# A change to a kernel

A Trainium2 kernel in Tile for eight cores. Each change is traced through the code before it is run; then its result is given, and at the end why.

## The inputs

From the reference program:

~~~python
D_MODEL = 2048
BATCH = 1
SEQ = 256
DEPTH = 1
PLE_DIM = 256
EPS = 1e-6
GM_CHUNK = 128
GM_GROUP_DIM = 128
GM_GROUPS = D_MODEL // 256
GM_WIDTH = GM_GROUPS * GM_GROUP_DIM
DN_HEAD_DIM = 128
DN_HEADS = D_MODEL // DN_HEAD_DIM
DN_WIDTH = DN_HEADS * DN_HEAD_DIM
DN_CONV = 4
DN_CHUNK = 64
D_FF = ((-(-(8 * D_MODEL) // 3) + 255) // 256) * 256
IN_SIZES = (2 * GM_WIDTH, 3 * DN_WIDTH, DN_WIDTH, DN_HEADS, DN_HEADS, 2 * D_MODEL)
IN_WIDTH = sum(IN_SIZES)
IN_SPLIT_POINTS = tuple(int(c) for c in np.cumsum(IN_SIZES)[:-1])
kernel_name = "hybrid_gmlp_gated_deltanet_block"
~~~

The reference program's inputs, by name, type and shape, before any split over the cores:

~~~text
x: bfloat16 [1, 256, 2048]
p: bfloat16 [1, 1, 256, 256]
norm_mix: bfloat16 [1, 2048]
w_in: bfloat16 [1, 2048, 14368]
gm_v_norm: bfloat16 [1, 1024]
gm_w_s: bfloat16 [1, 8, 128, 128]
gm_b_s: bfloat16 [1, 8, 128]
dn_conv_w: bfloat16 [1, 4, 6144]
dn_a_log: bfloat16 [1, 16]
dn_dt_bias: bfloat16 [1, 16]
dn_out_norm: bfloat16 [1, 128]
w_branch_a: bfloat16 [1, 1024, 2048]
w_branch_b: bfloat16 [1, 2048, 2048]
w_out: bfloat16 [1, 2048, 2048]
norm_ffn: bfloat16 [1, 2048]
w_gate_up: bfloat16 [1, 2048, 11264]
w_down: bfloat16 [1, 5632, 2048]
ple_norm: bfloat16 [1, 2048]
w_ple_gate: bfloat16 [1, 2048, 2048]
w_ple_proj: bfloat16 [1, 256, 2048]
norm_final: bfloat16 [2048]
~~~

## The kernel

This version passes the check below. Parts that the changes do not touch are left out, as marked.

~~~python
import numpy as np
import ml_dtypes
from concourse import mybir
import concourse.bass as bass
F16 = mybir.dt.float16
F32 = mybir.dt.float32
BF = mybir.dt.bfloat16
ACT = mybir.ActivationFunctionType
ALU = mybir.AluOpType
EPS = 1e-6
ALL = ("core_a", "core_b", "hbm")
GROUPS = [list(range(8))]
DFF = 5632
FC = DFF // 8
def input_shard_spec():
    return {
        "gm_v_norm": (None, ALL),
        "gm_w_s": (None, ALL, None, None),
        "gm_b_s": (None, ALL, None),
        "dn_a_log": (None, ALL),
        "dn_dt_bias": (None, ALL),
        "w_branch_a": (None, None, ALL),
# ... lines 23 to 44 left out
def kernel(tc, ins, outs):
# ... lines 46 to 49 left out
    V, S, G, T = nc.vector, nc.scalar, nc.gpsimd, nc.tensor
# ... lines 51 to 55 left out
    with es:
        P = es.enter_context(tc.sbuf_pool(name="main", bufs=1))
        W2 = es.enter_context(tc.sbuf_pool(name="work2", bufs=2))
        MM = es.enter_context(tc.psum_pool(name="mm", bufs=2))
        DN = es.enter_context(tc.psum_pool(name="dn", bufs=5))
        TP = es.enter_context(tc.psum_pool(name="tp", bufs=1))
        WR = es.enter_context(tc.sbuf_pool(name="ring", bufs=10))
# ... lines 63 to 65 left out
        PA = stage_a.__enter__()
        def ring(shape, dt, name):
            return WR.tile(shape, dt, name=name, tag="w")
        def x8(shape, dt, name):
            return X8.tile(shape, dt, name=name, tag="x")
        def y4(shape, dt, name):
            return Y4.tile(shape, dt, name=name, tag="y")
        def mm_ps(name):
            return MM.tile([128, 512], F32, name=name, tag="mm")
        def dn_ps(name, shape, dt=F32):
            return DN.tile(shape, dt, name=name, tag="dn")
        def tp_ps(name, shape, dt=F16):
            return TP.tile(shape, dt, name=name, tag="tp")
# ... lines 79 to 81 left out
        prma = PA.tile([16, 128], BF, name="prma")
# ... lines 83 to 87 left out
        prmc = PA.tile([24, 128], BF, name="prmc")
        prmb = PA.tile([6, 128], BF, name="prmb")
        bulk = []
        def load(dst, src, throttle=False):
            ins_ = nc.sync.dma_start(out=dst, in_=src)
            if throttle:
                tc.add_manual_dep(
                    ins_.ins, bulk[-3].ins.name,
                    mybir.DependencyInfo(mybir.DependencyClass.Sync, mybir.DependencyReason.DATA),
                    reason="bulk loads in flight",
                )
            bulk.append(ins_)
        def wcols(name, base, n, split=2, between=()):
            t = ring([128, 16, n], BF, name)
            step = 16 // split
            between = list(between)
            for k in range(0, 16, step):
                load(t[:, k : k + step, :], w_in[:, k : k + step, bass.ds(pid * n + base, n)])
                if between:
                    small(*between.pop(0))
            return t
        def small(dst, src):
            nc.sync.dma_start(out=dst, in_=src)
        cw = ins["dn_conv_w"][0].rearrange("j (s f) -> (j s) f", s=3)
        cw_h = [(prmc[h * 12 : h * 12 + 12, :], cw[:, bass.ds(pid * 256 + h * 128, 128)]) for h in range(2)]
        alog = PA.tile([128, 2], BF, name="alog")
        dtb = PA.tile([128, 2], BF, name="dtb")
        wk = wcols("wk", 4096, 256, 4, [*cw_h, (dtb[:], ins["dn_dt_bias"][0:1, :].to_broadcast([128, 2])), (alog[:], ins["dn_a_log"][0:1, :].to_broadcast([128, 2]))])
        wba = PA.tile([128, 16, 32], BF, name="wba")
        load(wba[:], w_in[:, :, 10240:10272])
        c32 = P.tile([128, 256], F32, name="c32")
        load(c32[:], c32_d[:])
        c16 = P.tile([128, 7 * 128], F16, name="c16")
# ... lines 121 to 129 left out
        ws_sb = PA.tile([128, 128], BF, name="ws_sb")
        small(ws_sb[:], ins["gm_w_s"][0, 0])
        bs_bc = PA.tile([128, 128], BF, name="bs_bc")
# ... lines 133 to 147 left out
        FCH = [(0, 256), (256, 256), (512, 192)]
        wgu = {}
        for f0, fn, kn in ((0, 256, 8), (256, 448, 4)):
# ... lines 151 to 165 left out
            if f0 == 0:
                x_own = P.tile([128, 2, 256], BF, name="x_own")
                load(x_own[:], x_d[:, :, bass.ds(pid * 256, 256)])
                pT_in = P.tile([128, 2, 256], BF, name="p_sb")
                load(pT_in[:], ins["p"][0, 0].rearrange("(t p) d -> p t d", p=128))
                wpp = P.tile([128, 2, 256], BF, name="w_pp")
                load(wpp[:], ins["w_ple_proj"][0].rearrange("(k p) n -> p k n", p=128))
                gfin = P.tile([128, 256], BF, name="gfin")
# ... lines 174 to 179 left out
        wsrc = P.tile([128, 512], BF, name="wsrc")
# ... lines 181 to 184 left out
        idb = P.tile([128, 128], BF, name="idb")
        make_identity(nc, idb[:])
        idh = P.tile([128, 128], F16, name="idh")
        idh_op = V.tensor_copy(idh[:], idb[:])
        onesb = P.tile([128, 128], BF, name="onesb")
        V.memset(onesb[:], 1.0)
        mhalf = P.tile([128, 16], F32, name="mhalf")
        V.memset(mhalf[:], -0.5)
        ones32 = P.tile([128, 16], F32, name="ones32")
        V.memset(ones32[:], 1.0)
        eul = P.tile([128, 2], F32, name="eul")
        V.memset(eul[:], float(np.e))
        r2048 = P.tile([128, 4], F32, name="r2048")
        V.memset(r2048[:], 1.0 / 2048)
        tl0 = P.tile([128, 1], F32, name="tl0")
        S.activation(tl0[:], mhalf[:, 0:1], ACT.Softplus)
        def bc(ap, n):
            return ap.to_broadcast([128, n])
        def rstd(ss, n, d, name, scale=1.0):
            t = W2.tile([128, n], F32, name="rs_t", tag=f"rs_t{n}")
            q = 1.0 / (scale * scale)
            V.tensor_scalar(out=t[:], in0=ss, scalar1=q / d, scalar2=q * EPS, op0=ALU.mult, op1=ALU.add)
            r = P.tile([128, n], F32, name=name)
            G.tensor_tensor(out=r[:], in0=t[:], in1=mhalf[:, :n], op=ALU.pow)
            return r
        vn = PA.tile([128, 2, 4, 128], F16, name="vn")
        V.memset(vn[:], 0.0)
        qdz = PA.tile([128, 2, 2, 2, 128], F16, name="qdz")
        V.memset(qdz[:], 0.0)
        g_mix = P.tile([128, 16], F32, name="g_mix")
# ... lines 215 to 217 left out
        act6 = PA.tile([128, 6, 256], F16, name="act6")
        xj = act6[:].rearrange("p a b -> p (a b)").bitcast(BF)
        hT = x8([128, 16, 256], F16, "hT")
        def after(inst, other, reason="activation table groups"):
            tc.add_manual_dep(
                inst.ins, other.ins.name,
                mybir.DependencyInfo(mybir.DependencyClass.NoSync, mybir.DependencyReason.DATA),
                reason=reason,
            )
        xss = [W2.tile([128, 2], F32, name="xss", tag="xss") for t in range(2)]
        xr, xj_ops = [], []
        for t in range(2):
            for c in range(2):
                sq_op = S.activation(xj[:, 0:1024], x_sb[:, t, c * 1024 : c * 1024 + 1024], ACT.Square, accum_out=xss[t][:, c : c + 1])
            st = W2.tile([128, 1], F32, name="xst", tag="xst")
            xjk = W2.tile([128, 2], F32, name="xjk", tag="xjk")
# ... lines 234 to 236 left out
            r = P.tile([128, 1], F32, name=f"xr{t}")
# ... lines 238 to 242 left out
                ps = dn_ps("xT", [128, 4, 128], BF)
# ... lines 244 to 266 left out
        sq = PA.tile([128, 4, 256], BF, name="sq")
# ... lines 268 to 273 left out
        rbc = P.tile([128, 256], F32, name="rbc")
        S.copy(rbc[:], prb[:].rearrange("p t i -> p (t i)"))
        def proj_fm(w, c0, n=256):
            ps = mm_ps("pfm")
            for k in range(16):
                T.matmul(ps[:, :n], lhsT=w[:, k, c0 : c0 + 128], rhs=hT[:, k, :], start=(k == 0), stop=(k == 15))
            return ps
        run = {}
        def open_run(dsts, n):
            run["with"] = tc.collective(replica_groups=GROUPS, shared_outs=dsts, sems=n)
            run["cc"] = run["with"].__enter__()
            run["sems"] = list(run["cc"].sems)
        def close_run():
            run["with"].__exit__(None, None, None)
        def allgather(dst, src, pattern, **how):
            sem = run["sems"].pop(0)
            inc = run["cc"].remote_dma_broadcast_einops(dst, src, remote_sem=sem, **(how or {"repeat": pattern}))
            run["cc"].wait_inc(sem, inc, acquire=[dst])
        def alltoall(dst, src, pattern):
            allgather(dst, src, None, rearrange=pattern)
        ya_all = y4([128, 8, 256], F16, "ya_all")
        yb_all = [y4([128, 8, 2, 128], F16, f"yb_all{t}") for t in range(2)]
        vss_all = P.tile([128, 8, 2], F32, name="vss_all")
# ... lines 297 to 300 left out
        x1s_all = [P.tile([128, 8, 1], F32, name=f"x1s_all{t}") for t in range(2)]
# ... lines 302 to 305 left out
        cwb = P.tile([128, 24], BF, name="cwb")
# ... lines 307 to 309 left out
        prmT = P.tile([128, 30], F32, name="prmT")
# ... lines 311 to 314 left out
        g_dno = P.tile([128, 1], F32, name="g_dno")
        V.tensor_scalar(out=g_dno[:], in0=prmT[:, 29:30], scalar1=0.5, scalar2=None, op0=ALU.mult)
        diag = PA.tile([128, 24, 128], BF, name="diag")
        pre = PA.tile([128, 6, 260], F16, name="pre")
        V.memset(pre[:, :, 0:3], 0.0)
        def conv_diag(sidx):
            dv = diag[:].rearrange("p (g s) f -> p s g f", s=3)[:, sidx]
            cv = cwb[:].rearrange("p (g s) -> p s g", s=3)[:, sidx]
            op = (V if sidx == 1 else G).tensor_tensor(
                out=dv, in0=idb[:].unsqueeze(1).to_broadcast([128, 8, 128]), in1=cv.unsqueeze(2).to_broadcast([128, 8, 128]), op=ALU.mult
            )
            if sidx != 1:
                after(op, ea_op, "decays first")
            return op
        def conv_in(sidx, h, w):
            ti = sidx * 2 + h
            ps = proj_fm(w, h * 128)
            V.tensor_tensor(out=pre[:, ti, 3:259], in0=ps[:, :256], in1=rbc[:], op=ALU.mult)
        def conv(sidx, h):
# ... lines 334 to 340 left out
            th = W2.tile([128, 256], F32, name="cth", tag="cth")
# ... lines 342 to 352 left out
        sm = lambda name: PA.tile([128, 2, 2], F32, name=name)
# ... lines 354 to 363 left out
        ea = PA.tile([128, 2], F32, name="ea")
# ... lines 365 to 375 left out
        g3 = PA.tile([128, 3, 4], BF, name="g3")
        gr = PA.tile([128, 4], F32, name="gr")
        V.tensor_copy(g3[:, 0, :], ggf)
        V.tensor_tensor(out=gr[:], in0=ggf, in1=g3[:, 0, :], op=ALU.subtract)
        V.tensor_copy(g3[:, 1, :], gr[:])
        V.tensor_tensor(out=g3[:, 2, :], in0=gr[:], in1=g3[:, 1, :], op=ALU.subtract)
# ... lines 382 to 388 left out
        gcs = PA.tile([128, 8], F32, name="gcs")
        V.tensor_copy(gcs[:], pg[:])
        dec = PA.tile([128, 4, 128], F32, name="dec")
        for a in range(4):
            S.activation(dec[:, a, :], growp[:, a, :], ACT.Abs, scale=-1.0, bias=gcs[:, a : a + 1])
        dec_exp = S.activation(dec[:], dec[:], ACT.Exp, scale=-1.0)
        tb = sm("tb")
        after(S.activation(tb[:], bb[:], ACT.Tanh, scale=0.5), first_sp)
        beta = PA.tile([128, 4], F32, name="beta")
        V.tensor_scalar(out=beta[:], in0=tb[:].rearrange("p t h -> p (t h)"), scalar1=1.0, scalar2=0.5, op0=ALU.add, op1=ALU.mult)
        bhalf = PA.tile([128, 4], F32, name="bhalf")
        V.tensor_scalar(out=bhalf[:], in0=beta[:], scalar1=0.5, scalar2=None, op0=ALU.mult)
        def l2(s):
            pn = dn_ps("pn", [128, 2, 2])
            for t in range(2):
                for h in range(2):
                    T.matmul(pn[:, t, h : h + 1], lhsT=sq[:, 2 * s + h, t * 128 : (t + 1) * 128], rhs=onesb[:, 0:1], start=True, stop=True)
            nt = PA.tile([128, 4], F32, name=f"nt{s}")
            scale = 128.0 if s == 0 else 1.0
            V.tensor_scalar(out=nt[:], in0=pn[:].rearrange("p t h -> p (t h)"), scalar1=4.0 * EPS, scalar2=scale, op0=ALU.add, op1=ALU.mult)
            return nt
        kbg = PA.tile([128, 4, 128], F16, name="kbg")
        ktl = PA.tile([128, 4, 128], F16, name="ktl")
        vb = PA.tile([128, 4, 128], F16, name="vb")
        M = PA.tile([128, 4, 128], F16, name="M")
        Y = PA.tile([128, 4, 128], F16, name="Y")
        Ml = [PA.tile([128, 4, 128], F16, name=f"Ml{l}") for l in range(5)]
        qkT = PA.tile([128, 4, 128], F16, name="qkT")
        X = [PA.tile([128, 4, 128], F16, name=f"X{i}") for i in range(2)]
        Xt = [PA.tile([128, 4, 128], F16, name=f"Xt{i}") for i in range(2)]
        W1 = PA.tile([128, 4, 128], F16, name="W1")
        nwT = PA.tile([128, 4, 128], F16, name="nwT")
        Sst = [PA.tile([128, 2, 128], F16, name=f"Sst{i}") for i in range(2)]
        on = PA.tile([128, 4, 128], F16, name="on")
        yb = [P.tile([128, 2, 128], F16, name=f"yb{t}") for t in range(2)]
        nk = l2(1)
        rc = PA.tile([128, 4], F32, name="rc")
        V.reciprocal(rc[:], nk[:])
        bn = PA.tile([128, 4], F32, name="bn")
        V.tensor_mul(bn[:], beta[:], rc[:])
        pms = []
        for t in range(2):
            sl = slice(t * 128, (t + 1) * 128)
            pm = dn_ps("pm", [128, 2, 128])
            for h in range(2):
                T.matmul(pm[:, h, :], lhsT=act6[:, 2 + h, sl], rhs=act6[:, 2 + h, sl], start=True, stop=True)
            pms.append(pm)
        for t in range(2):
            a2 = slice(2 * t, 2 * t + 2)
            mb = lambda m: m.unsqueeze(1).to_broadcast([128, 2, 128])
            for h in range(2):
                a = 2 * t + h
# ... lines 441 to 443 left out
            V.tensor_tensor(out=Y[:, a2, :], in0=M[:, a2, :], in1=mb(m_lvl[0]), op=ALU.mult)
            ptm = dn_ps("ptm", [128, 2, 128])
            for h in range(2):
                T.matmul(ptm[:, h, :], lhsT=idh[:], rhs=idh[:], start=True, stop=False)
                T.matmul(ptm[:, h, :], lhsT=Y[:, 2 * t + h, :], rhs=idh[:], start=False, stop=True)
            S.copy(Xt[0][:, a2, :], ptm[:])
            V.tensor_tensor(out=Ml[0][:, a2, :], in0=M[:, a2, :], in1=mb(m_lvl[1]), op=ALU.mult)
            x0_op = V.tensor_tensor(out=X[0][:, a2, :], in0=Y[:, a2, :], in1=mb(idh[:]), op=ALU.add)
        for l in range(1, 5):
            e = V if l < 2 else G
            ml_op = e.tensor_tensor(out=Ml[l][:], in0=M[:], in1=m_lvl[l + 1].unsqueeze(1).to_broadcast([128, 4, 128]), op=ALU.mult)
        def inv_level(l):
            xc, xtc, xn, xtn = X[l % 2], Xt[l % 2], X[1 - l % 2], Xt[1 - l % 2]
            for t in range(2):
                a2 = slice(2 * t, 2 * t + 2)
                pw = dn_ps("pw", [128, 2, 128])
                for h in range(2):
                    a = 2 * t + h
                    T.matmul(pw[:, h, :], lhsT=Ml[l][:, a, :], rhs=xtc[:, a, :], start=True, stop=True)
                    S.copy(W1[:, a, :], pw[:, h, :])
                px = dn_ps("px", [128, 2, 128])
                for h in range(2):
                    a = 2 * t + h
                    T.matmul(px[:, h, :], lhsT=xc[:, a, :], rhs=W1[:, a, :], start=True, stop=True)
                    V.tensor_tensor(out=xtn[:, a, :], in0=px[:, h, :], in1=xtc[:, a, :], op=ALU.add)
                if l < 4:
                    px1 = dn_ps("px1", [128, 2, 128])
                    for h in range(2):
                        a = 2 * t + h
                        T.matmul(px1[:, h, :], lhsT=idh[:], rhs=xc[:, a, :], start=True, stop=False)
                        T.matmul(px1[:, h, :], lhsT=W1[:, a, :], rhs=xc[:, a, :], start=False, stop=True)
                    S.copy(xn[:, a2, :], px1[:])
        conv_diag(0)
        conv_diag(2)
# ... lines 478 to 492 left out
        decq = PA.tile([128, 4, 128], F32, name="decq")
        G.tensor_tensor(out=decq[:], in0=dec[:], in1=m_incl.unsqueeze(1).to_broadcast([128, 4, 128]), op=ALU.mult)
        egc = PA.tile([128, 4], F32, name="egc")
        S.activation(egc[:], gcs[:, 0:4], ACT.Exp)
        etl = PA.tile([128, 4], F32, name="etl")
        V.tensor_sub(etl[:], gcs[:, 4:8], gcs[:, 0:4])
        S.activation(etl[:], etl[:], ACT.Exp)
        egrow = PA.tile([128, 4, 128], F32, name="egrow")
        last_exp = S.activation(egrow[:], growp[:], ACT.Exp)
        egl = PA.tile([128, 4], F32, name="egl")
        V.tensor_copy(egl[:, 0:2], egrow[:, 0:2, 127])
        V.tensor_copy(egl[:, 2:4], egrow[:, 2:4, 63])
        kgs = PA.tile([128, 4], F32, name="kgs")
        V.scalar_tensor_tensor(out=kgs[:], in0=egc[:], scalar=-1.0, in1=bn[:], op0=ALU.mult, op1=ALU.mult)
        vbs = PA.tile([128, 4], F32, name="vbs")
        G.tensor_tensor(out=vbs[:], in0=nk[:], in1=mhalf[:, :4], op=ALU.pow)
        after(V.tensor_mul(vbs[:], vbs[:], bhalf[:]), x0_op, "system first")
        nq = l2(0)
        nqe = PA.tile([128, 4], F32, name="nqe")
        V.tensor_scalar(out=nqe[:], in0=nq[:], scalar1=EPS, scalar2=None, op0=ALU.mult)
# ... lines 513 to 519 left out
        zs = PA.tile([128, 2, 256], F16, name="zs")
        for t in range(2):
            sl = slice(t * 128, (t + 1) * 128)
            a2 = slice(2 * t, 2 * t + 2)
            ptk = tp_ps("ptk", [128, 4, 128])
            for h in range(2):
                T.transpose(ptk[:, h, :], act6[:, 2 + h, sl], idh[:])
                T.transpose(ptk[:, 2 + h, :], act6[:, 4 + h, sl], idh[:])
            for h in range(2):
                a = 2 * t + h
                V.tensor_scalar(out=kbg[:, a, :], in0=ptk[:, h, :], scalar1=kgs[:, a : a + 1], scalar2=None, op0=ALU.mult)
                V.tensor_scalar(out=vb[:, a, :], in0=ptk[:, 2 + h, :], scalar1=vbs[:, a : a + 1], scalar2=None, op0=ALU.mult)
                S.activation(ktl[:, a, :], ptk[:, h, :], ACT.Copy, scale=etl[:, a : a + 1])
            pqk = dn_ps("pqk", [128, 2, 128])
            for h in range(2):
                T.matmul(pqk[:, h, :], lhsT=act6[:, 2 + h, sl], rhs=act6[:, h, sl], start=True, stop=True)
            V.tensor_tensor(out=qkT[:, a2, :], in0=pqk[:], in1=decq[:, a2, :], op=ALU.mult)
            pwt = dn_ps("pwt", [128, 2, 128])
            for h in range(2):
                T.matmul(pwt[:, h, :], lhsT=kbg[:, 2 * t + h, :], rhs=Ti[2 * t + h], start=True, stop=True)
            S.copy(nwT[:, a2, :], pwt[:])
        chains = {}
        def chain(inst, key):
            if key in chains:
                after(inst, chains[key], "accumulation group order")
            chains[key] = inst
        def closed(inst, key):
            tc.add_manual_dep(
                inst.ins, chains[key].ins.name,
                mybir.DependencyInfo(mybir.DependencyClass.Sync, mybir.DependencyReason.DATA),
                reason="accumulation group closed",
            )
        pvs, pos, oss_, ptos = {}, {}, {}, {}
        first = lambda n: n == 0
        def scan_u(n):
            t = n // 2
            pvs[n] = dn_ps("pv", [128, 2, 128])
            for h in range(2):
                a = 2 * t + h
                chain(T.matmul(pvs[n][:, h, :], lhsT=Ti[a], rhs=vb[:, a, :], start=h == 0, stop=first(n) and h == 1), ("pv", n))
        def scan_v(n):
            t, c = n // 2, n % 2
            r = slice(c * 64, c * 64 + 64)
            for h in range(2):
                if not first(n):
                    chain(T.matmul(pvs[n][:, h, :], lhsT=nwT[:, 2 * t + h, :], rhs=Sst[n % 2][:, h, :], start=False, stop=h == 1), ("pv", n))
            closed(S.copy(vn[r, c, 2 * t : 2 * t + 2, :], pvs[n][r, :, :]), ("pv", n))
        egi = PA.tile([128, 2, 2, 128], F16, name="egi")
        after(
            G.tensor_tensor(
                out=egi[:].rearrange("p n h i -> p (n h) i"), in0=idh[:].unsqueeze(1).to_broadcast([128, 4, 128]),
                in1=egl[:].unsqueeze(2).to_broadcast([128, 4, 128]), op=ALU.mult,
            ),
            ml_op, "levels first",
        )
        psns = {}
        def scan_e(n):
            psns[n] = dn_ps("psn", [128, 2, 128])
            for h in range(2):
                chain(T.matmul(psns[n][:, h, :], lhsT=egi[:, n - 1, h, :], rhs=Sst[n % 2][:, h, :], start=h == 0, stop=False), ("psn", n))
        def scan_s(n):
            t, c = n // 2, n % 2
            if first(n):
                psns[n] = dn_ps("psn", [128, 2, 128])
            for h in range(2):
                a = 2 * t + h
                chain(
                    T.matmul(psns[n][:, h, :], lhsT=ktl[:, a, :], rhs=vn[:, c, a, :], start=first(n) and h == 0, stop=h == 1),
                    ("psn", n),
                )
            closed(V.tensor_copy(Sst[1 - n % 2][:], psns[n][:]), ("psn", n))
        def scan_o(n):
            t, c = n // 2, n % 2
            if c == 0:
                pos[t] = dn_ps("po", [128, 2, 128])
            for h in range(2):
                a = 2 * t + h
                chain(T.matmul(pos[t][:, h, :], lhsT=qkT[:, a, :], rhs=vn[:, c, a, :], start=c == 0 and h == 0, stop=False), ("po", t))
                if not first(n):
                    chain(
                        T.matmul(pos[t][:, h, :], lhsT=qdz[:, h, t, c, :], rhs=Sst[n % 2][:, h, :], start=False, stop=c == 1 and h == 1),
                        ("po", t),
                    )
        def out_stats(t):
            oss = W2.tile([128, 2], F32, name="oss", tag="oss")
            jk = W2.tile([128, 2, 128], BF, name="ojunk", tag="ojunk")
            for h in range(2):
                closed(S.activation(jk[:, h, :], pos[t][:, h, :], ACT.Square, accum_out=oss[:, h : h + 1]), ("po", t))
            V.scalar_tensor_tensor(out=oss[:], in0=oss[:], scalar=1.0 / 128, in1=nqe[:, 2 * t : 2 * t + 2], op0=ALU.mult, op1=ALU.add)
            oss_[t] = P.tile([128, 2], F32, name=f"ro{t}")
            G.tensor_tensor(out=oss_[t][:], in0=oss[:], in1=mhalf[:, :2], op=ALU.pow)
        def out_norm(t):
            ro = oss_[t]
            S.activation(on[:, 2 * t, :], pos[t][:, 0, :], ACT.Copy, scale=ro[:, 0:1])
            V.tensor_scalar(out=on[:, 2 * t + 1, :], in0=pos[t][:, 1, :], scalar1=ro[:, 1:2], scalar2=None, op0=ALU.mult)
        def out_send(t):
            sl = slice(t * 128, (t + 1) * 128)
            pto = tp_ps("pto", [128, 2, 128])
            for h in range(2):
                T.transpose(pto[:, h, :], on[:, 2 * t + h, :], idh[:])
            V.scalar_tensor_tensor(
                out=yb[t][:], in0=pto[:], scalar=g_dno[:, 0:1], in1=zs[:, :, sl], op0=ALU.mult, op1=ALU.mult
            )
            allgather(yb_all[t][:], yb[t][:], "R p h f -> S p R h f")
        gv = PA.tile([128, 2, 128], F32, name="gv")
        vss = P.tile([128, 2], F32, name="vss")
        for t in range(2):
            ps = mm_ps("pgv")
            for k in range(16):
                T.matmul(ps[:, :128], lhsT=hT[:, k, t * 128 : (t + 1) * 128], rhs=wgm[:, k, 0:128], start=(k == 0), stop=(k == 15))
            gi_ = S.activation(gv[:, t, :], ps[:, :128], ACT.Gelu, scale=xr[t][:, 0:1])
            after(gi_, last_exp)
            jk = W2.tile([128, 128], BF, name="gjunk", tag="gjunk")
            S.activation(jk[:], gv[:, t, :], ACT.Square, accum_out=vss[:, t : t + 1])
        allgather(vss_all[:], vss[:], "R p f -> S p R f")
        uT = PA.tile([128, 256], F32, name="uT")
        ps = proj_fm(wgm, 128)
        V.tensor_tensor(out=uT[:], in0=ps[:, :256], in1=rbc[:], op=ALU.mult)
        last_gelu = S.activation(uT[:], uT[:], ACT.Gelu)
        after(last_gelu, gi_)
        wst = PA.tile([128, 128], BF, name="wst")
        psw = tp_ps("psw", [128, 128], BF)
        T.transpose(psw[:], ws_sb[:], idb[:])
        causal = PA.tile([128, 128], BF, name="causal")
        V.memset(causal[:], 1.0)
        G.affine_select(out=causal[:], in_=causal[:], pattern=[[1, 128]], compare_op=ALU.is_ge, fill=0.0, base=0, channel_multiplier=-1)
        V.tensor_tensor(out=wst[:], in0=psw[:], in1=causal[:], op=ALU.mult)
        rvs = {}
        def gate_stats():
            vst = P.tile([128, 2], F32, name="vst")
            V.tensor_reduce(out=vst[:], in_=vss_all[:].rearrange("p r t -> p t r"), axis=mybir.AxisListType.X, op=ALU.add)
            rvs[0] = rstd(vst[:], 2, 1024, "rv")
        def gate_norm():
            rvs[1] = PA.tile([128, 2, 128], F16, name="vnorm")
            for t in range(2):
                V.tensor_scalar(out=rvs[1][:, t, :], in0=gv[:, t, :], scalar1=rvs[0][:, t : t + 1], scalar2=None, op0=ALU.mult)
        def gate_mix():
            psv = dn_ps("psv", [128, 2, 128])
            for t in range(2):
                T.matmul(psv[:, t, :], lhsT=rvs[1][:, t, :], rhs=wst[:], start=True, stop=True)
            ya = P.tile([128, 256], F16, name="ya")
            yat = PA.tile([128, 2, 128], F32, name="yat")
            V.scalar_tensor_tensor(
                out=yat[:], in0=psv[:], scalar=g_gmv, in1=bs_bc[:].unsqueeze(1).to_broadcast([128, 2, 128]),
                op0=ALU.mult, op1=ALU.add,
            )
            V.tensor_tensor(out=ya[:], in0=yat[:].rearrange("p t i -> p (t i)"), in1=uT[:], op=ALU.mult)
            allgather(ya_all[:], ya[:], "R p f -> S p R f")
        fillers = []
        waiting = []
        def flush():
            while waiting:
                waiting.pop(0)()
        def queue_proj(w, c0, t, evac):
            box = {}
            def step(k):
                if k == 0:
                    if len(waiting) > 1:
                        flush()
                    box["ps"] = mm_ps("pfill")
                T.matmul(
                    box["ps"][:, :128], lhsT=w[:, k, c0 : c0 + 128], rhs=hT[:, k, t * 128 : (t + 1) * 128],
                    start=(k == 0), stop=(k == 15),
                )
                if k == 15:
                    waiting.append(lambda: evac(box["ps"]))
            for k in range(16):
                fillers.append((step, k))
        def fill(n):
            for _ in range(min(n, len(fillers))):
                f, k = fillers.pop(0)
                f(k)
        def z_evac(h, t):
            def evac(ps):
                th = W2.tile([128, 128], F32, name="zth", tag="zth")
                zr = W2.tile([128, 256], F32, name="zr", tag="cth")[:, 0:128]
                V.tensor_tensor(out=zr, in0=ps[:, :128], in1=rbc[:, t * 128 : (t + 1) * 128], op=ALU.mult)
                S.activation(th[:], zr, ACT.Tanh, scale=0.5)
                V.scalar_tensor_tensor(
                    out=zs[:, h, t * 128 : (t + 1) * 128], in0=th[:], scalar=1.0, in1=zr, op0=ALU.add, op1=ALU.mult
                )
            return evac
        gates = P.tile([128, 4, 256], F32, name="gates")
        def gate_evac(gi, t):
            def evac(ps):
                g_ = gates[:, gi, t * 128 : (t + 1) * 128]
                V.tensor_tensor(out=g_, in0=ps[:, :128], in1=rbc[:, t * 128 : (t + 1) * 128], op=ALU.mult)
                S.activation(g_, g_, ACT.Tanh, scale=0.5)
            return evac
        for t in range(2):
            for h in range(2):
                queue_proj(wz, h * 128, t, z_evac(h, t))
        for t in range(2):
            for gi in range(4):
                queue_proj(wga if gi < 2 else wgb, (gi % 2) * 128, t, gate_evac(gi, t))
        ET = mybir.EngineType
        order = tc.manual_schedule(engines={ET.PE, ET.Activation, ET.DVE, ET.Pool})
        order.__enter__()
        scan_u(0)
        scan_u(1)
        scan_v(0)
        fill(8)
        scan_s(0)
        scan_o(0)
        fill(9)
        scan_v(1)
        flush()
        scan_e(1)
        fill(8)
        scan_s(1)
        flush()
        gate_stats()
        scan_o(1)
        out_stats(0)
        scan_u(2)
        scan_u(3)
        fill(6)
        scan_v(2)
        flush()
        scan_e(2)
        fill(8)
        scan_s(2)
        out_norm(0)
        flush()
        scan_o(2)
        fill(7)
        scan_v(3)
        gate_norm()
        flush()
        out_send(0)
        fill(10)
        gate_mix()
        scan_o(3)
        out_stats(1)
        flush()
        fill(16)
        flush()
        xT = P.tile([128, 2, 256], BF, name="xT_own")
        xgT = P.tile([128, 2, 256], F32, name="xgT")
        gsc = P.tile([128, 4], F32, name="gsc")
        gh = P.tile([128, 2], F32, name="gh")
        def x_prep():
            px = dn_ps("pxo", [128, 2, 256], BF)
            for m in range(2):
                for t in range(2):
                    T.transpose(px[:, m, t * 128 : (t + 1) * 128], x_own[:, t, m * 128 : (m + 1) * 128], idb[:])
            V.tensor_copy(xT[:], px[:])
            V.tensor_tensor(out=xgT[:], in0=px[:], in1=gsc[:, 0:2].unsqueeze(2).to_broadcast([128, 2, 256]), op=ALU.mult)
        pT = P.tile([128, 2, 256], BF, name="pT")
        pph = P.tile([128, 2, 256], F16, name="pph")
        def p_tr():
            pst = dn_ps("pst", [128, 2, 256], BF)
            for t in range(2):
                for k in range(2):
                    T.transpose(pst[:, k, t * 128 : (t + 1) * 128], pT_in[:, t, k * 128 : (k + 1) * 128], idb[:])
            V.tensor_copy(pT[:], pst[:])
        def p_proj():
            ps = mm_ps("pph_ps")
            for t in range(2):
                for k in range(2):
                    T.matmul(ps[:, t * 256 : (t + 1) * 256], lhsT=pT[:, k, t * 128 : (t + 1) * 128], rhs=wpp[:, k, :], start=(k == 0), stop=(k == 1))
            S.mul(pph[:].rearrange("p t f -> p (t f)"), ps[:], 0.5)
            S.mul(gfs[:], gfin[:], 1.0 / 64.0)
        gfs = P.tile([128, 256], F16, name="gfs")
        V.tensor_scalar(out=gsc[:], in0=prmT[:, 24:28], scalar1=1.0 / 16.0, scalar2=None, op0=ALU.mult)
        V.tensor_scalar(out=gh[:], in0=prmT[:, 24:26], scalar1=1.0 / 32.0, scalar2=None, op0=ALU.mult)
        stage_a.__exit__(None, None, None)
        PB = es.enter_context(tc.sbuf_pool(name="stageB", bufs=1, reuse_waits="tile"))
        PW = [(0, 128), (128, 64), (192, 64)]
        mT = [P.tile([128, 2, 128], F16, name=f"mT{t}") for t in range(2)]
        x1T = PB.tile([128, 2, 2, 128], F32, name="x1T")
        x1g = PB.tile([128, 2, 2, 128], F32, name="x1g")
        wd = [ring([128, 2, 2048], BF, f"w_d{q}") for q in range(3)]
        wpg = ring([128, 16, 256], BF, "w_pg")
        def late_loads(inst):
            def late(dst, src):
                tc.add_manual_dep(
                    nc.sync.dma_start(out=dst, in_=src).ins, inst.ins.name,
                    mybir.DependencyInfo(mybir.DependencyClass.Sync, mybir.DependencyReason.DATA),
                    reason="exchanges first",
                )
            wd_v = ins["w_down"][0]
# ... lines 802 to 807 left out
        x1p = PB.tile([128, 2, 2, 128], F16, name="x1p")
        x2p = PB.tile([128, 2, 2, 128], F16, name="x2p")
        x1s = P.tile([128, 2], F32, name="x1s")
        x2s = P.tile([128, 2], F32, name="x2s")
        x2_all_ = x8([128, 2, 2, 8, 128], F16, "x2_all")
        x2_all = [[x2_all_[:, t, m] for m in range(2)] for t in range(2)]
        x2s_all = [P.tile([128, 8, 1], F32, name=f"x2s_all{t}") for t in range(2)]
        x3p = [P.tile([128, 256], F16, name=f"x3p{t}") for t in range(2)]
        x3s = [P.tile([128, 2], F32, name=f"x3s{t}") for t in range(2)]
        x3s_all = [P.tile([128, 8, 2], F32, name=f"x3s_all{t}") for t in range(2)]
        x3_all = [PB.tile([128, 8, 256], F16, name=f"x3_all{t}") for t in range(2)]
        rsp = [[PB.tile([128, 8, PW[c][1]], F16, name=f"rsp{t}{c}") for c in range(3)] for t in range(2)]
        rs_all = [[PB.tile([128, 8, 128], F16, name=f"rs_all{t}{m}") for m in range(2)] for t in range(2)]
        x2h = PB.tile([128, 2, 256], F16, name="x2h")
        fT = PB.tile([128, 2, 6, 128], F16, name="fT")
        ma = P.tile([128, 2, 2, 128], F32, name="ma")
        def branch_a(t):
# ... lines 825 to 832 left out
            V.scalar_tensor_tensor(
                out=ma[:, t], in0=gates[:, 0:2, sl], scalar=1.0, in1=ps[:, :256].rearrange("p (m i) -> p m i", m=2),
                op0=ALU.add, op1=ALU.mult,
            )
        pbs = {}
        def branch_mm(t, m):
            if m == 0:
                pbs[t] = mm_ps("pb")
            for k in range(16):
                T.matmul(
                    pbs[t][:, m * 128 : (m + 1) * 128], lhsT=wba_b[:, k, m * 128 : (m + 1) * 128],
                    rhs=yb_all[t][:, k // 2, k % 2, :], start=(k == 0), stop=(k == 15),
                )
        def branch_send(t):
            sl = slice(t * 128, (t + 1) * 128)
            tmp = W2.tile([128, 2, 128], F32, name="mtmp", tag="mtmp")
            V.scalar_tensor_tensor(out=tmp[:], in0=gates[:, 2:4, sl], scalar=1.0, in1=pbs[t][:, :256].rearrange("p (m i) -> p m i", m=2), op0=ALU.add, op1=ALU.mult)
            last_ = V.tensor_tensor(out=mT[t][:], in0=tmp[:], in1=ma[:, t], op=ALU.add)
            allgather(mT_all[t], mT[t][:], "R p h f -> S p R h f")
            return last_
        xhs = {}
        def square_sum(src, acc, q):
            jk = W2.tile([128, 256], BF, name="njunk", tag="njunk")
            S.activation(jk[:, : src.shape[-1]], src, ACT.Square, scale=(q / 2048.0) ** 0.5, accum_out=acc)
        def recv_rstd(sums, name, q):
            n = sums.shape[2]
            ss = W2.tile([128, 1], F32, name="rss", tag="rss")
            jk = W2.tile([128, 8, n], F32, name="sjunk", tag=f"sjunk{n}")
            V.scalar_tensor_tensor(
                out=jk[:], in0=sums, scalar=q * EPS / (8 * n), in1=ones32[:, : 8 * n].rearrange("p (r n) -> p r n", r=8),
                op0=ALU.add, op1=ALU.mult, accum_out=ss[:],
            )
            r = P.tile([128, 1], F32, name=name)
            G.tensor_tensor(out=r[:], in0=ss[:], in1=mhalf[:, 0:1], op=ALU.pow)
            return r
        QF, QP, QZ = 1.0 / 256, 1.0 / 64, 1.0 / 4096
        def attn_out(t):
            for m in range(2):
                sl = slice(t * 128, (t + 1) * 128)
                ps = dn_ps("po_", [128, 128])
                for k in range(16):
                    T.matmul(
                        ps[:], lhsT=wout[:, k, m * 128 : (m + 1) * 128], rhs=mT_all[t][:, k // 2, k % 2, :],
                        start=(k == 0), stop=(k == 15),
                    )
                V.scalar_tensor_tensor(out=x1p[:, t, m, :], in0=ps[:], scalar=gh[:, m : m + 1], in1=xgT[:, m, sl], op0=ALU.mult, op1=ALU.add)
                allgather(x1_all[t][m], x1p[:, t, m, :], "R p f -> S p R f")
                V.scalar_tensor_tensor(out=x1T[:, t, m, :], in0=ps[:], scalar=0.5, in1=xT[:, m, sl], op0=ALU.mult, op1=ALU.add)
                S.activation(x1g[:, t, m, :], x1T[:, t, m, :], ACT.Copy, scale=gsc[:, 2 + m : 3 + m])
            xhs[t] = W2.tile([128, 2, 128], F16, name="xh", tag="xh")
            S.copy(xhs[t][:], x1T[:, t])
        def token_sums(t, acc, q, dst):
            pt = tp_ps("ptn", [128, 2, 128])
            for m in range(2):
                T.transpose(pt[:, m, :], xhs[t][:, m, :], idh[:])
            square_sum(pt[:].rearrange("p m f -> p (m f)"), acc, q)
            allgather(dst, acc, "R p f -> S p R f")
            return pt
        rf, fts, ups = {}, {}, {}
        def up_mm(t, ci, k0, k1):
            ks = [2 * r + m for m in range(2) for r in range(8)]
            kt = lambda k: x1_all[t][k % 2][:, k // 2, :]
            fn = FCH[ci][1]
            if k0 == 0:
                ups[t, ci] = mm_ps("pgu")
            ps = ups[t, ci]
            for i in range(k0, k1):
                k = ks[i]
                T.matmul(
                    ps[:, : 2 * fn].rearrange("p (g f) -> p g f", g=2), lhsT=kt(k), rhs=wgu[ci, k],
                    start=(i == 0), stop=(i == 15),
                )
        def up_act(t, ci):
            ps, fn, r = ups[t, ci], FCH[ci][1], rf[t]
            sg = W2.tile([128, 256], F32, name="sg", tag="sg")
            S.activation(sg[:, :fn], ps[:, :fn], ACT.Silu, scale=r[:, 0:1])
            ft = W2.tile([128, 256], F16, name="ft", tag="ft")
            if fn < 256:
                V.memset(ft[:, fn:256], 0.0)
            V.scalar_tensor_tensor(
                out=ft[:, :fn], in0=ps[:, fn : 2 * fn], scalar=r[:, 0:1], in1=sg[:, :fn], op0=ALU.mult, op1=ALU.mult
            )
            fts[t, ci] = ft
            if fn < 256 and t == 0:
                V.memset(wd[2][64:128, 1, :], 0.0)
        def up_tr(t, ci):
            fn, ft = FCH[ci][1], fts[t, ci]
            pt = tp_ps("pft", [128, 2, 128])
            for m in range(2):
                T.transpose(pt[:, m, :], ft[:, m * 128 : m * 128 + 128], idh[:])
            V.tensor_copy(fT[:, t, 2 * ci : 2 * ci + 2, :], pt[:])
        DG = [(0, 0, 4), (0, 4, 4), (1, 0, 8), (2, 0, 4), (2, 4, 4)]
        pds = {}
        def down_mm(t, gi, ms):
            c, s0, ns = DG[gi]
            o, pw = PW[c]
            if ms[0] == 0:
                pds[gi] = dn_ps("pd", [128, 512])
            pv_ = pds[gi][:, : ns * pw].rearrange("p (s f) -> p s f", s=ns)
            for m in ms:
                wv_ = wd[m // 2][:, m % 2, :].rearrange("p (s f) -> p s f", s=8)[:, s0 : s0 + ns, o : o + pw]
                T.matmul(pv_, lhsT=fT[:, t, m, :], rhs=wv_, start=(m == 0), stop=(m == 5))
            if ms[-1] == 5:
                (S.copy if gi in (1, 2, 4) else V.tensor_copy)(rsp[t][c][:, s0 : s0 + ns, :], pv_)
                if s0 + ns == 8:
                    lo = 64 if c == 2 else 0
                    alltoall(rs_all[t][c > 0][:, :, lo : lo + pw], rsp[t][c][:], "R p S f -> S p R f")
        def ffn_down(t):
            down_mm(t, 0, [0, 1, 2, 3])
            down_mm(t, 1, [0, 1, 2, 3])
            up_tr(t, 2)
            down_mm(t, 2, [0, 1])
            down_mm(t, 0, [4, 5])
            down_mm(t, 1, [4, 5])
            down_mm(t, 2, [2, 3, 4, 5])
            down_mm(t, 3, [0, 1, 2, 3, 4, 5])
            down_mm(t, 4, [0, 1, 2, 3, 4, 5])
        def residual2(t, m):
            ps = dn_ps("prs", [128, 128])
            for r in range(8):
                T.matmul(ps[:], lhsT=rs_all[t][m][:, r, :], rhs=idh[:], start=(r == 0), stop=(r == 7))
            V.scalar_tensor_tensor(out=x2p[:, t, m, :], in0=ps[:], scalar=gsc[:, 2 + m : 3 + m], in1=x1g[:, t, m, :], op0=ALU.mult, op1=ALU.add)
            allgather(x2_all[t][m], x2p[:, t, m, :], "R p f -> S p R f")
            if m == 0:
                xhs[t] = W2.tile([128, 2, 128], F16, name="xh", tag="xh")
            V.tensor_tensor(out=xhs[t][:, m, :], in0=ps[:], in1=x1T[:, t, m, :], op=ALU.add)
        def residual2_sums(t):
            pt = token_sums(t, x2s[:, t : t + 1], QP, x2s_all[t][:])
            V.tensor_tensor(out=x2h[:, t, :], in0=pt[:].rearrange("p m f -> p (m f)"), in1=pph[:, t, :], op=ALU.add)
        pples = {}
        def ple_mm(t, m, n):
            if m == 0:
                pples[t, n] = dn_ps("pple", [128, 128])
            for r in range(8):
                T.matmul(
                    pples[t, n][:], lhsT=x2_all[t][m][:, r, :], rhs=wpg[:, 2 * r + m, n * 128 : (n + 1) * 128],
                    start=(m == 0 and r == 0), stop=(m == 1 and r == 7),
                )
        rps = {}
        def ple_rstd(t):
            rps[t] = recv_rstd(x2s_all[t][:], f"rp{t}", QP)
        ths, x3t = {}, {}
        half = [slice(n * 128, (n + 1) * 128) for n in range(2)]
        def ple_tanh(t, n):
            ths[t, n] = W2.tile([128, 128], F16, name="th", tag="th")
            S.activation(ths[t, n][:], pples[t, n][:], ACT.Tanh, scale=rps[t][:, 0:1])
        def ple_mix(t, ns):
            for n in ns:
                x3t[t, n] = W2.tile([128, 128], F16, name="x3", tag="x3")
                V.tensor_tensor(out=x3t[t, n][:], in0=ths[t, n][:], in1=pph[:, t, half[n]], op=ALU.mult)
            for n in ns:
                V.tensor_tensor(out=x3t[t, n][:], in0=x3t[t, n][:], in1=x2h[:, t, half[n]], op=ALU.add)
            for n in ns:
                square_sum(x3t[t, n][:], x3s[t][:, n : n + 1], QZ)
                V.tensor_tensor(out=x3p[t][:, half[n]], in0=x3t[t, n][:], in1=gfs[:, half[n]], op=ALU.mult)
        def ple_send(t, n):
            if n == 1:
                allgather(x3s_all[t][:], x3s[t][:], "R p f -> S p R f")
            allgather(x3_all[t][:, :, half[n]], x3p[t][:, half[n]], "R p f -> S p R f")
        rzs, obs = {}, {}
        def final_rstd(t):
            rzs[t] = recv_rstd(x3s_all[t][:], f"rz{t}", QZ)
        def finish(t):
            r = rzs[t]
            ob = y4([128, 8, 256], BF, f"ob{t}")
            ov = out[0, t * 128 : (t + 1) * 128, :].rearrange("p (r f) -> p r f", r=8)
            src = lambda a, b: x3_all[t][:, a:b, :]
            S.activation(ob[:, 5:8, :], src(5, 8), ACT.Copy, scale=r[:, 0:1])
            for a, b in ((0, 1), (1, 3), (3, 5)):
                V.tensor_scalar(out=ob[:, a:b, :], in0=src(a, b), scalar1=r[:, 0:1], scalar2=None, op0=ALU.mult)
            for a, b in ((0, 1), (1, 3), (3, 5), (5, 8)):
                nc.sync.dma_start(out=ov[:, a:b, :], in_=ob[:, a:b, :])
        def keep_warm(n):
            ps = dn_ps("keep", [128, 512])
            for _ in range(n):
                T.matmul(ps[:], lhsT=wsrc[:, 0:128], rhs=wsrc[:], start=True, stop=True)
        x_prep()
        p_tr()
        fill(8)
        out_norm(1)
        flush()
        fill(16)
        out_send(1)
        flush()
        fill(16)
        flush()
        fill(16)
        flush()
        p_proj()
        fill(len(fillers) - 64)
        flush()
        branch_a(0)
        branch_mm(0, 0)
        branch_mm(0, 1)
        branch_send(0)
        for _ in range(4):
            fill(16)
            flush()
        attn_out(0)
        branch_a(1)
        branch_mm(1, 0)
        tl = W2.tile([128, 1], F32, name="silu_load", tag="xst")
# ... lines 1035 to 1037 left out
        late_loads(branch_send(1))
        up_mm(0, 0, 0, 16)
        rf[0] = recv_rstd(x1s_all[0][:], "rf0", QF)
        up_act(0, 0)
        attn_out(1)
        up_mm(0, 1, 0, 8)
        up_tr(0, 0)
        up_mm(0, 1, 8, 16)
        token_sums(1, x1s[:, 1:2], QF, x1s_all[1][:])
        close_run()
        open_run(
            [rs_all[t][m][:] for t in range(2) for m in range(2)] + [x2_all[t][m] for t in range(2) for m in range(2)]
            + [a[:] for a in x2s_all] + [a[:] for a in x3_all] + [a[:] for a in x3s_all], 18,
        )
        for t in range(2):
            if t == 1:
                up_mm(t, 0, 0, 16)
                rf[t] = recv_rstd(x1s_all[t][:], f"rf{t}", QF)
                up_act(t, 0)
                residual2(0, 0)
                residual2(0, 1)
                up_mm(t, 1, 0, 8)
                up_tr(t, 0)
                up_mm(t, 1, 8, 16)
                residual2_sums(0)
            up_act(t, 1)
            up_mm(t, 2, 0, 8)
            up_tr(t, 1)
            up_mm(t, 2, 8, 16)
            up_act(t, 2)
            if t == 1:
                ple_rstd(0)
# ... lines 1070 to 1101 left out
~~~

## The check

Each version is built for the chip and then run in the instruction-level simulator with its race detector on. The run must end, and the outputs must be finite and agree with the reference within bounds. A version can fail by a data race, a semaphore race, a deadlock, NaN or inf, wrong values, a read of memory that it has not written, or a refusal by the build. The simulator fills memory that was never written with NaN and refuses most reads of bytes that still belong to an earlier tile. Tile gives a tile its slot at its first write; tiles of one tag take their slots in the order in which the code first writes them, while other ready work may be reordered; a deadlock over slots is found when the kernel is built.

## Change 1, to the kernel above

~~~diff
--- before.py
+++ after.py
@@ -499,6 +499,7 @@
         S.activation(etl[:], etl[:], ACT.Exp)
         egrow = PA.tile([128, 4, 128], F32, name="egrow")
         last_exp = S.activation(egrow[:], growp[:], ACT.Exp)
+        after(last_exp, dec_exp, "masks first")
         egl = PA.tile([128, 4], F32, name="egl")
         V.tensor_copy(egl[:, 0:2], egrow[:, 0:2, 127])
         V.tensor_copy(egl[:, 2:4], egrow[:, 2:4, 63])
@@ -609,9 +610,9 @@
             oss_[t] = P.tile([128, 2], F32, name=f"ro{t}")
             G.tensor_tensor(out=oss_[t][:], in0=oss[:], in1=mhalf[:, :2], op=ALU.pow)
         def out_norm(t):
-            ro = oss_[t]
-            S.activation(on[:, 2 * t, :], pos[t][:, 0, :], ACT.Copy, scale=ro[:, 0:1])
-            V.tensor_scalar(out=on[:, 2 * t + 1, :], in0=pos[t][:, 1, :], scalar1=ro[:, 1:2], scalar2=None, op0=ALU.mult)
+            V.tensor_tensor(
+                out=on[:, 2 * t : 2 * t + 2, :], in0=pos[t][:], in1=oss_[t][:].unsqueeze(2).to_broadcast([128, 2, 128]), op=ALU.mult
+            )
         def out_send(t):
             sl = slice(t * 128, (t + 1) * 128)
             pto = tp_ps("pto", [128, 2, 128])
@@ -667,9 +668,12 @@
             allgather(ya_all[:], ya[:], "R p f -> S p R f")
         fillers = []
         waiting = []
+        late_evacs = []
         def flush():
+            while late_evacs:
+                late_evacs.pop(0)()
             while waiting:
-                waiting.pop(0)()
+                late_evacs.append(waiting.pop(0)())
         def queue_proj(w, c0, t, evac):
             box = {}
             def step(k):
@@ -689,15 +693,18 @@
             for _ in range(min(n, len(fillers))):
                 f, k = fillers.pop(0)
                 f(k)
+        zths = PA.tile([128, 2, 2, 128], F16, name="zths")
+        zrs = PA.tile([128, 2, 2, 128], F16, name="zrs")
         def z_evac(h, t):
             def evac(ps):
-                th = W2.tile([128, 128], F32, name="zth", tag="zth")
-                zr = W2.tile([128, 256], F32, name="zr", tag="cth")[:, 0:128]
+                th, zr = zths[:, h, t, :], zrs[:, h, t, :]
                 V.tensor_tensor(out=zr, in0=ps[:, :128], in1=rbc[:, t * 128 : (t + 1) * 128], op=ALU.mult)
-                S.activation(th[:], zr, ACT.Tanh, scale=0.5)
-                V.scalar_tensor_tensor(
-                    out=zs[:, h, t * 128 : (t + 1) * 128], in0=th[:], scalar=1.0, in1=zr, op0=ALU.add, op1=ALU.mult
-                )
+                S.activation(th, zr, ACT.Tanh, scale=0.5)
+                def rest():
+                    V.scalar_tensor_tensor(
+                        out=zs[:, h, t * 128 : (t + 1) * 128], in0=th, scalar=1.0, in1=zr, op0=ALU.add, op1=ALU.mult
+                    )
+                return rest
             return evac
         gates = P.tile([128, 4, 256], F32, name="gates")
         def gate_evac(gi, t):
@@ -705,6 +712,7 @@
                 g_ = gates[:, gi, t * 128 : (t + 1) * 128]
                 V.tensor_tensor(out=g_, in0=ps[:, :128], in1=rbc[:, t * 128 : (t + 1) * 128], op=ALU.mult)
                 S.activation(g_, g_, ACT.Tanh, scale=0.5)
+                return lambda: None
             return evac
         for t in range(2):
             for h in range(2):
@@ -728,9 +736,9 @@
         fill(8)
         scan_s(1)
         flush()
-        gate_stats()
         scan_o(1)
         out_stats(0)
+        gate_stats()
         scan_u(2)
         scan_u(3)
         fill(6)
@@ -739,21 +747,22 @@
         scan_e(2)
         fill(8)
         scan_s(2)
+        flush()
         out_norm(0)
+        gate_norm()
+        scan_o(2)
+        fill(6)
+        scan_v(3)
+        fill(6)
+        out_send(0)
+        fill(4)
         flush()
-        scan_o(2)
-        fill(7)
-        scan_v(3)
-        gate_norm()
-        flush()
-        out_send(0)
-        fill(10)
         gate_mix()
         scan_o(3)
         out_stats(1)
+        fill(8)
         flush()
-        fill(16)
-        flush()
+        fill(8)
         xT = P.tile([128, 2, 256], BF, name="xT_own")
         xgT = P.tile([128, 2, 256], F32, name="xgT")
         gsc = P.tile([128, 4], F32, name="gsc")
@@ -763,8 +772,8 @@
             for m in range(2):
                 for t in range(2):
                     T.transpose(px[:, m, t * 128 : (t + 1) * 128], x_own[:, t, m * 128 : (m + 1) * 128], idb[:])
-            V.tensor_copy(xT[:], px[:])
-            V.tensor_tensor(out=xgT[:], in0=px[:], in1=gsc[:, 0:2].unsqueeze(2).to_broadcast([128, 2, 256]), op=ALU.mult)
+            S.copy(xT[:], px[:])
+            G.tensor_tensor(out=xgT[:], in0=xT[:], in1=gsc[:, 0:2].unsqueeze(2).to_broadcast([128, 2, 256]), op=ALU.mult)
         pT = P.tile([128, 2, 256], BF, name="pT")
         pph = P.tile([128, 2, 256], F16, name="pph")
         def p_tr():
@@ -772,7 +781,7 @@
             for t in range(2):
                 for k in range(2):
                     T.transpose(pst[:, k, t * 128 : (t + 1) * 128], pT_in[:, t, k * 128 : (k + 1) * 128], idb[:])
-            V.tensor_copy(pT[:], pst[:])
+            S.copy(pT[:], pst[:])
         def p_proj():
             ps = mm_ps("pph_ps")
             for t in range(2):
@@ -947,10 +956,20 @@
             down_mm(t, 2, [2, 3, 4, 5])
             down_mm(t, 3, [0, 1, 2, 3, 4, 5])
             down_mm(t, 4, [0, 1, 2, 3, 4, 5])
+        rsums = PB.tile([128, 2, 4, 128], F16, name="rsums")
+        def core_sum(t, m):
+            s_ = rsums[:, m]
+            V.tensor_tensor(out=s_, in0=rs_all[t][m][:, 0:4, :], in1=rs_all[t][m][:, 4:8, :], op=ALU.add)
+            V.tensor_tensor(out=s_[:, 0:2, :], in0=s_[:, 0:2, :], in1=s_[:, 2:4, :], op=ALU.add)
+            V.tensor_tensor(out=s_[:, 0, :], in0=s_[:, 0, :], in1=s_[:, 1, :], op=ALU.add)
         def residual2(t, m):
-            ps = dn_ps("prs", [128, 128])
-            for r in range(8):
-                T.matmul(ps[:], lhsT=rs_all[t][m][:, r, :], rhs=idh[:], start=(r == 0), stop=(r == 7))
+            if t == 0:
+                ps = tp_ps("prt", [128, 128])
+                T.transpose(ps[:], rsums[:, m, 0, :], idh[:])
+            else:
+                ps = dn_ps("prs", [128, 128])
+                for r in range(8):
+                    T.matmul(ps[:], lhsT=rs_all[t][m][:, r, :], rhs=idh[:], start=(r == 0), stop=(r == 7))
             V.scalar_tensor_tensor(out=x2p[:, t, m, :], in0=ps[:], scalar=gsc[:, 2 + m : 3 + m], in1=x1g[:, t, m, :], op0=ALU.mult, op1=ALU.add)
             allgather(x2_all[t][m], x2p[:, t, m, :], "R p f -> S p R f")
             if m == 0:
@@ -1006,6 +1025,8 @@
             ps = dn_ps("keep", [128, 512])
             for _ in range(n):
                 T.matmul(ps[:], lhsT=wsrc[:, 0:128], rhs=wsrc[:], start=True, stop=True)
+        fill(8)
+        flush()
         x_prep()
         p_tr()
         fill(8)
@@ -1054,10 +1075,12 @@
                 up_mm(t, 0, 0, 16)
                 rf[t] = recv_rstd(x1s_all[t][:], f"rf{t}", QF)
                 up_act(t, 0)
+                core_sum(0, 0)
+                core_sum(0, 1)
+                up_mm(t, 1, 0, 8)
+                up_tr(t, 0)
                 residual2(0, 0)
                 residual2(0, 1)
-                up_mm(t, 1, 0, 8)
-                up_tr(t, 0)
                 up_mm(t, 1, 8, 16)
                 residual2_sums(0)
             up_act(t, 1)
~~~

### Trace

1. The diff in order.
   - `after(last_exp, dec_exp, ...)`: one ordering edge on the Activation queue.
   - `out_norm`: two instructions become one Vector `tensor_tensor` over `pos[t]` (PSUM, tag "dn") and `oss_[t]`, out `on[:, 2t:2t+2, :]`.
   - `flush` gains `late_evacs`. Each evac returns a closure, which the next flush runs.
   - `z_evac`: `th`, `zr` move from W2 tiles to `zths`, `zrs` (PA, F16, 1024 bytes per partition each). The write of `zs` moves into `rest()`.
   - `gate_evac` returns an empty lambda.
   - Schedule: `gate_stats`, `gate_norm`, `out_send(0)`, the fills and the flushes move.
   - `x_prep`, `p_tr`: copies go to Activation, and the `xgT` product goes to Pool reading `xT`.
   - `core_sum` and `rsums` (PB, 2048 bytes) are new. `residual2(0, m)` uses one transpose in tag "tp".
   - `fill(8)`, `flush()` before `x_prep()`; the `residual2(0, *)` calls move later.

2. Exp edge. `dec_exp` is issued earlier in the code than `last_exp`, both on Activation, so the edge points backward and no cycle can form. Closed.

3. `out_norm`. Is the new operand pair legal? `in0=pos[t][:]` is the only PSUM tensor, and `in1` is the SBUF tile `oss_[t]` [128,2] broadcast to [128,2,128]. The output is F16 in SBUF. The Trainium skill's PSUM page allows one PSUM tensor input per Vector instruction. `oss_[t]` is written by the Pool `pow` in `out_stats(t)`, itself fed by the Activation squares that are `closed` on the "po" group. Data dependencies therefore put this read behind the group's last matmul and the Activation reads of the bank. Closed.

4. Deferred closures: are all returned values callable? The only queued evacs are `z_evac` (returns `rest`) and `gate_evac` (returns a lambda). `late_evacs.pop(0)()` never meets None. The closures capture `h`, `t`, `th`, `zr` per call, so no late binding error arises. Closed.

5. Who writes `zs` before `out_send(0)` reads it? The read is `in1=zs[:, :, sl]` with `sl` = 0:128, so both h=0 and h=1. The only visible writer is `rest()`, and no memset follows `zs = PA.tile(...)`. Projections are queued p0=(h0,t0), p1=(h1,t0), p2=(h0,t1), p3=(h1,t1), then eight gates, 16 steps each. Counting steps:
   - `fill(8)`: 8. `fill(9)`: 17. p0 ends at 16; step 17 is p1's k=0 with one waiting entry, so no inner flush.
   - After `scan_v(1)`, `flush()`: p0's multiply and tanh are emitted, `late_evacs=[rest p0]`.
   - `fill(8)`: 25. After `scan_s(1)`, `flush()`: `rest p0` writes `zs[:, 0, 0:128]`. Both lists are empty.
   - `fill(6)`: 31. After `scan_v(2)`, `flush()`: p1 is one step short, nothing happens.
   - `fill(8)`: 39. p1 ends at 32; step 33 is p2's k=0 with one waiting entry.
   - After `scan_s(2)`, `flush()`: at its start `late_evacs` is empty. It then emits p1's multiply and tanh, leaving `late_evacs=[rest p1]`.

6. Does anything run `rest p1` before `out_send(0)`? The lines that follow are `out_norm(0)`, `gate_norm()`, `scan_o(2)`, `fill(6)` (45), `scan_v(3)`, `fill(6)` (51), `out_send(0)`. No explicit flush lies among them. The inner flush needs `k == 0` and `len(waiting) > 1`. The only k=0 here is step 49, p3's first, and at that point `waiting=[p2]`, length 1. So no flush occurs, and `rest p1` runs only at the `flush()` after `fill(4)`.

7. Could scheduling turn this round? Dependencies follow the order in which code issues accesses. The Vector instruction in `out_send(0)` comes before the write of `zs[:, 1, 0:128]`, so the later write is at most a write-after-read. The block is also inside `manual_schedule` with DVE among its engines, which keeps this Vector order. The tile has its slot already from `rest p0`, so its h=1, t=0 bytes are simply unwritten. The read happens on every schedule, and its product would enter `yb[0]` and be broadcast into `yb_all[0]`.

8. Does the same fault reach t=1? Counts continue: `fill(4)` 55 and flush (`rest p1`, evac p2); `fill(8)` 63 and flush (`rest p2`); `fill(8)` 71; `fill(8)` 79 and flush (evac p3, p3 having ended at 64); `fill(8)` 87; after `out_norm(1)` flush runs `rest p3`, then evacs p4. `fill(16)` gives 103, then `out_send(1)` reads `zs` for t=1, written by then. Closed for t=1.

9. Fill totals. Three more fills follow 87 in all, reaching 135, so 57 of 192 remain. `fill(len(fillers) - 64)` is `fill(-7)`; `range(-7)` is empty. The four later `fill(16)` calls drain 57. The t=0 gates p4 to p7 end at step 128 and are flushed before `branch_send(0)`. branch_a's body is partly left out; the verdict does not need it.

10. `gate_stats` and `gate_norm`. `gate_stats()` still precedes `gate_norm()`, so `rvs[0]` exists; `gate_mix()` follows `gate_norm()`. Closed.

11. `x_prep`. Pool reads `xT` and `gsc`, both SBUF, which respects the rule against Pool touching PSUM. `S.copy(xT[:], px[:])` precedes that read, and `gsc` is written before the call. Closed by those lines.

12. `core_sum`. The halves 0:4 and 4:8 reduce to slot 0 of `rsums[:, m]`, with separate halves for m=0 and m=1. `core_sum(0, 0)` and `core_sum(0, 1)` precede both `residual2` calls. The transpose has F16 input and `tp_ps` F16 output, matching dtypes. The in-place adds overwrite exactly the first operand's elements. Closed.

13. Weighing. One fault stands, certain on every schedule: `out_send(0)` reads `zs[:, 1, 0:128]` before `rest` for (h=1, t=0) is issued. The expected failure is a read of unwritten memory; NaN in the branch would be its consequence if the run went on.

Verdict before the run: it reads memory that it has not written, or goes out of bounds (chance of passing: 3 in 100).

### Result

The version read memory that it had not written, or went out of bounds.

~~~text
concourse.bass_interp.WorkerFailure: Worker process crashed during simulation: 1 (exit code 1), 2 (exit code 1), 3 (exit code 1), 4 (exit code 1), 5 (exit code 1), 6 (exit code 1), 7 (exit code 1), 8 (exit code 1)
Worker 1 raised RuntimeError: Attempt to read data for sbuf tensor zs_857 (id: 125) accessed memory that's partially uninitialized
(The other workers' errors are in this exception's `raised`, and on stderr.)
~~~

## Trying a fix

Steps 5 to 7 found this: `zs_857` in the message is `zs`, partially uninitialized because its h=1, t=0 bytes await `rest` of p1 at `out_send(0)`. The repair must run that closure between the tanh and the send; a `flush()` there keeps the deferral.

~~~diff
--- before.py
+++ after.py
@@ -755,4 +755,5 @@
         scan_v(3)
         fill(6)
+        flush()
         out_send(0)
         fill(4)
~~~

The new flush first runs the p1 closure, completing `zs[:, :, 0:128]`, then evacuates p2, whose sixteen matmuls ended at step 48 of 51. The next flush writes p2's part, and p3's is still written before `out_send(1)`. No fill count or tile is added, and the failing version already got through the build. The main risk is a later fault that the early stop hid, such as one in the new sums or in left-out lines. Chance of passing: 88 in 100.

The patched version passed the check.

The run confirms that one flush before `out_send(0)` lets the simulated check pass; the patched version was not run on a chip. The patch cures the fault, since the write of `zs` is now issued before its read. It keeps the deferral, but places p2's multiply and tanh ahead of the send's Vector instruction, a little more order than the fault needs. The printed code shows no second place to mend.

## Why change 1 failed

The rule comes from the code's order: a dependency can only make a read wait for a write issued before it, so a deferred write needs its closure run before the consumer is issued. In the kernel before the change, the evacuation call wrote `zs` itself, so one flush after p1's last step was enough: the one after `out_norm(0)`. A second flush, after `gate_norm()`, also stood before `out_send(0)`. The change made the write need two flushes and left only one there. By the code a chip would be harmed too (not run): the read takes whatever `zs` holds there, and the product goes through `yb[0]` to every core.

The trace in hindsight. The forecast was right and reached the real cause. Steps 5 and 6 decided it, and both hold. Recounted against the code, the totals 17, 25, 31, 39, 51, 55, 87, 103 and 135 hold, as do 57 left over and `fill(-7)`. The clearance of t=1 in step 8 is borne out by the patched version, which adds its flush only before `out_send(0)` and leaves every fill count as it was; there p2's closure runs one flush sooner, after step 55, and p3's runs where step 8 puts it. Step 9 left `branch_a` aside, and nothing rested on it. The trace named no second fault, and the run of the patched version showed none.

To carry over. When an evacuation is split so that its final write is deferred to the next flush, count the steps to each consumer and check that at least two flushes, counting any made inside a fill, fall between the projection's last step and the first read of its output. Check this again whenever a flush or a fill is moved.
